# A change to a kernel

A Trainium2 kernel in Tile. Each change is traced through the code before it is run; then its result is given, and at the end why.

## The inputs

From the reference program:

~~~python
D_MODEL = 1024
BATCH = 1
SEQ = 256
DEPTH = 2
N_A_LAYERS = DEPTH // 2
N_B_LAYERS = DEPTH - N_A_LAYERS
N_DENSE_FFN = (DEPTH + 1) // 2
N_MOE_FFN = DEPTH // 2
RMS_EPS = 1e-6
ROPE_THETA = 500000.0
NEG_INF = -1e30
MLA_HEADS = 16
MLA_NOPE_DIM = 64
MLA_ROPE_DIM = 32
MLA_V_DIM = 64
MLA_Q_LORA = 384
MLA_KV_LORA = 256
MLA_QK_DIM = MLA_NOPE_DIM + MLA_ROPE_DIM
MLA_DOWN_DIM = MLA_Q_LORA + MLA_KV_LORA + MLA_ROPE_DIM
Q_BLOCK = 128
DSW_BRANCHES = ((128, 1), (512, 4), (2048, 16))
N_BR = len(DSW_BRANCHES)
DSW_HEADS = 16
DSW_HEAD_DIM = 64
DSW_ROT_DIM = DSW_HEAD_DIM // 4
DSW_WIDTH = DSW_HEADS * DSW_HEAD_DIM
DSW_BLOCK = 128
FFN_DIM = 2816
N_EXPERTS = 8
TOP_K = 2
EXPERT_DIM = 3584
kernel_name = "yoco_mla_dilated_moe_trunk"
_drawn_inputs = setup_inputs
def setup_inputs(seed: int = 0) -> dict:
    key = jax.random.key(seed)
    ks = iter(jax.random.split(key, 32))
    def w(shape, fan_in):
        return jax.random.normal(next(ks), shape, jnp.float32) * (fan_in ** -0.5)
    def gain(shape):
        return 1.0 + 0.05 * jax.random.normal(next(ks), shape, jnp.float32)
    x = jax.random.normal(next(ks), (BATCH, SEQ, D_MODEL), jnp.float32)
    offs = jax.random.randint(next(ks), (BATCH, 1), 0, 8192, dtype=jnp.int32)
    positions = offs + jnp.arange(SEQ, dtype=jnp.int32)[None, :]
    return {
        "x": x,
        "positions": positions,
        "norm_attn": gain((DEPTH, D_MODEL)),
        "norm_ffn": gain((DEPTH, D_MODEL)),
        "mla_w_down": w((N_A_LAYERS, D_MODEL, MLA_DOWN_DIM), D_MODEL),
        "mla_q_norm": gain((N_A_LAYERS, MLA_Q_LORA)),
        "mla_w_uq": w((N_A_LAYERS, MLA_Q_LORA, MLA_HEADS * MLA_QK_DIM), MLA_Q_LORA),
        "mla_kv_norm": gain((N_A_LAYERS, MLA_KV_LORA)),
        "mla_w_ukv": w((N_A_LAYERS, MLA_KV_LORA, MLA_HEADS * (MLA_NOPE_DIM + MLA_V_DIM)), MLA_KV_LORA),
        "mla_w_o": w((N_A_LAYERS, MLA_HEADS * MLA_V_DIM, D_MODEL), MLA_HEADS * MLA_V_DIM),
        "dsw_kv_norm": gain((D_MODEL,)),
        "dsw_w_kv": w((D_MODEL, 2 * N_BR * DSW_WIDTH), D_MODEL),
        "dsw_w_q": w((N_B_LAYERS, D_MODEL, N_BR * DSW_WIDTH), D_MODEL),
        "dsw_w_o": w((N_B_LAYERS, DSW_WIDTH, D_MODEL), DSW_WIDTH),
        "ffn_w_gate": w((N_DENSE_FFN, D_MODEL, FFN_DIM), D_MODEL),
        "ffn_w_up": w((N_DENSE_FFN, D_MODEL, FFN_DIM), D_MODEL),
        "ffn_w_down": w((N_DENSE_FFN, FFN_DIM, D_MODEL), FFN_DIM),
        "moe_router": w((N_MOE_FFN, D_MODEL, N_EXPERTS), D_MODEL),
        "moe_w_gate": w((N_MOE_FFN, N_EXPERTS, D_MODEL, EXPERT_DIM), D_MODEL),
        "moe_w_up": w((N_MOE_FFN, N_EXPERTS, D_MODEL, EXPERT_DIM), D_MODEL),
        "moe_w_down": w((N_MOE_FFN, N_EXPERTS, EXPERT_DIM, D_MODEL), EXPERT_DIM),
        "final_norm": gain((D_MODEL,)),
    }
def setup_inputs(seed=0):
    import zlib
    import numpy as np
    out = dict(_drawn_inputs(seed))
    spreads = {}
    factors = {}
    for name, (base, spread) in spreads.items():
        noise = np.random.default_rng([zlib.crc32(name.encode()), seed]).standard_normal(out[name].shape)
        drawn = base * np.exp(spread * noise) if base else spread * noise
        out[name] = __import__('jax').numpy.asarray(drawn.astype(out[name].dtype))
    for name, factor in factors.items():
        out[name] = (out[name] * factor).astype(out[name].dtype)
    return out
~~~

## The kernel

This version passes the check below. Parts that the changes do not touch are left out, as marked.

~~~python
import math
from collections import deque
from contextlib import ExitStack
import numpy as np
import concourse.bass as bass
import concourse.bacc as bacc
import concourse.tile as tile
from concourse import mybir
F32 = mybir.dt.float32
F32R = mybir.dt.float32r
BF16 = mybir.dt.bfloat16
I32 = mybir.dt.int32
AF = mybir.ActivationFunctionType
OP = mybir.AluOpType
AX = mybir.AxisListType
PSUM = bass.MemoryType.PSUM
P = 128
T = 256
NT = T // P
D = 1024
KD = D // P
EPS = 1e-6
THETA = 500000.0
NEG = -1e30
MLA_H, NOPE, ROPE, VD = 16, 64, 32, 64
QL, KVL = 384, 256
BR = ((128, 1), (512, 4), (2048, 16))
NBR, DH, HD, ROT = 3, 16, 64, 16
DK = T + P
FFN = 2816
FCH = [512] * 5 + [256]
FK = FFN // P
NE, ED = 8, 3584
EC = ED // 512
C_ID = 0
C_IOTA = 128
C_TIE = C_IOTA + 128
C_FREQ = C_TIE + 64
C_ROW = C_FREQ + 2
C_N = C_ROW + 1
HALVES = (slice(0, 512), slice(512, 1024))
def _constants():
    c = np.zeros((P, C_N), np.float32)
    i = np.arange(P)
    c[:, C_ID:C_ID + P] = np.eye(P)
    m = np.zeros((P, T + NT * DK), np.float32)
    m[:, P:T] = np.where(i[None] <= i[:, None], 0.0, NEG)
    tok = 4 * (np.arange(T) % 64) + np.arange(T) // 64
    for tt in range(NT):
        q = tok[tt * P:(tt + 1) * P]
        key = np.concatenate([np.tile(tok, (P, 1)), np.tile(q.reshape(2, 64).repeat(64, 0), (1, 2))], 1)
        br = np.zeros((P, DK), int)
        br[:64, T:], br[64:, T:] = np.repeat([1, 2], 64), np.repeat([2, 1], 64)
        window, dil = np.array(BR)[br].transpose(2, 0, 1)
        dist = q[:, None] - key
        ok = (dist >= 0) & (dist <= window) & (dist % dil == 0)
        m[:, T + tt * DK:T + (tt + 1) * DK] = np.where(ok, 0.0, NEG)
    c[:, C_IOTA:C_IOTA + P] = i[None]
    c[:, C_ROW] = i
    e = np.arange(NE)
    c[:, C_TIE:C_TIE + 64] = np.where(e[None] < e[:, None], 0.0, np.finfo(np.float32).tiny).reshape(1, 64)
    for j, (half, groups) in enumerate(((ROPE // 2, (0, ROPE // 2)), (ROT // 2, (0,)))):
        f = np.power(np.float32(THETA), -np.arange(half, dtype=np.float32) * np.float32(1.0 / half))
        for s in range(0, P, 64):
            for g in groups:
                c[s + g:s + g + half, C_FREQ + j] = -f
                c[s + 32 + g:s + 32 + g + half, C_FREQ + j] = f
    return c, m
RS, PS = 2048, 1024
RAW, RAW_MORE, HL = 5, 6, 5
WARM = 16
FTAIL = 4
class Stream:
    def __init__(self, nc):
        self.nc = nc
        self.tiles, self.pieces = [], []
        self.free = deque()
        self.raw, self.left = {}, {}
        self.n_dma = self.n_split = self.n_taken = 0
        self.ready = deque()
        self.halves = None
    def add(self, src, ks, n):
        i = len(self.tiles)
        self.tiles.append((src, sum(ks) * n))
        at = 0
        for k in ks:
            self.pieces.append((i, at, k, n))
            at += k * n
        self.left[i] = len(ks)
    def add_raw(self, pool, n, tag="raw"):
        self.free.extend([(pool, tag)] * n)
        self.load()
    def load(self):
        while self.n_dma < len(self.tiles) and self.free:
            src, n = self.tiles[self.n_dma]
            pool = self.free.popleft()
            t = pool[0].tile([P, RS], F32, name="raw", tag=pool[1])
            self.nc.sync.dma_start(t[:, :n], src)
            self.raw[self.n_dma] = (t, pool)
            self.n_dma += 1
    def split(self):
        if self.n_split >= len(self.pieces):
            return False
        i, at, k, n = self.pieces[self.n_split]
        if i not in self.raw:
            return False
        t, pool = self.raw[i]
        s = k * n
        wh = self.halves.tile([P, PS], F32R, name="wh")
        wl = self.halves.tile([P, PS], F32R, name="wl")
        self.nc.scalar.copy(wh[:, :s], t[:, at:at + s])
        self.nc.vector.tensor_sub(wl[:, :s], t[:, at:at + s], wh[:, :s].bitcast(F32))
        self.ready.append((wh, wl))
        self.n_split += 1
        self.left[i] -= 1
        if not self.left[i]:
            del self.raw[i]
            self.free.append(pool)
            self.load()
        return True
    def take(self):
        self.n_taken += 1
        while self.n_split < self.n_taken + HL - 2 and self.split():
            pass
        _, _, k, n = self.pieces[self.n_taken - 1]
        wh, wl = self.ready.popleft()
        return wh[:, :k * n].rearrange("p (k n) -> p k n", k=k), wl[:, :k * n].rearrange("p (k n) -> p k n", k=k), k
def rest_of_experts(nc, tc, a, h, x, over, psum, sb, ident):
    V, A, PE = nc.vector, nc.scalar, nc.tensor
    xT = sb.tile([P, KD, T], F32, name="xT")
    for tt in range(NT):
        for j in range(2):
            b = psum.tile([P, 512], F32, name="b4", tag="b4")
            for k in range(4):
                PE.transpose(b[:, k * P:(k + 1) * P], x[:, tt, (4 * j + k) * P:(4 * j + k + 1) * P], ident)
            V.tensor_copy(xT[:, 4 * j:4 * j + 4, tt * P:(tt + 1) * P], b.rearrange("p (k t) -> p k t", k=4))
    for e in range(NE):
        with tc.For_i(0, EC) as c:
            w = {}
            for nm in ("moe_gate", "moe_up", "moe_down"):
                w[nm] = sb.tile([P, 2, RS], F32, name=nm)
                nc.sync.dma_start(w[nm], a[nm][e, bass.ds(c, 1)].rearrange("c t p n -> p (c t) n"))
                w[nm] = w[nm].rearrange("p t n -> p (t n)")
            for tt in range(NT):
                ps = []
                for i, nm in enumerate(("moe_gate", "moe_up")):
                    b = psum.tile([P, 512], F32, name=f"b{i}", tag=f"b{i}")
                    for k in range(KD):
                        PE.matmul(b, xT[:, k, tt * P:(tt + 1) * P], w[nm][:, k * 512:(k + 1) * 512], start=k == 0, stop=k == KD - 1)
                    ps.append(b)
                sg = sb.tile([P, 512], F32, name="sg")
                A.activation(sg, ps[0], AF.Silu)
                V.tensor_mul(sg, ps[1], sg)
                b = psum.tile([P, 512], F32, name="b2", tag="b2")
                for k in range(4):
                    PE.transpose(b[:, k * P:(k + 1) * P], sg[:, k * P:(k + 1) * P], ident)
                hT = sb.tile([P, 512], F32, name="hT")
                A.copy(hT, b)
                for n in range(2):
                    b = psum.tile([P, 512], F32, name="b3", tag="b3")
                    for k in range(4):
                        PE.matmul(b, hT[:, k * P:(k + 1) * P], w["moe_down"][:, (4 * n + k) * 512:(4 * n + k + 1) * 512],
                                  start=k == 0, stop=k == 3)
                    y = h[:, tt, n * 512:(n + 1) * 512]
                    V.scalar_tensor_tensor(y, b, over[:, tt, e:e + 1], y, op0=OP.mult, op1=OP.add)
def build(nc, tc, ctx, a, out):
    def pool(stack, name, bufs=1, space=None):
        kw = {} if space is None else {"space": space}
        return stack.enter_context(tc.tile_pool(name=name, bufs=bufs, reuse_waits="tile", **kw))
    const = pool(ctx, "const")
    psum = pool(ctx, "psum", 1, PSUM)
    state = pool(ctx, "state")
    gains = pool(ctx, "gains")
    tiny = pool(ctx, "tiny", 3)
    V, A, G, PE = nc.vector, nc.scalar, nc.gpsimd, nc.tensor
    S = Stream(nc)
    def add_tiles(w, n):
        per, m = w.shape[2] // n, PS // n
        for t in range(w.shape[0]):
            S.add(w[t], [min(m, per - i) for i in range(0, per, m)], n)
    w = a["w_down_q"]
    for i in range(2):
        S.add(w[0, :, i * 2 * QL:(i + 1) * 2 * QL], [2], QL)
    add_tiles(w[1:], QL)
    add_tiles(a["w_down_kv"], 288)
    for g in range(4):
        add_tiles(a["w_uq"][g:g + 1], 384)
# ... lines 188 to 190 left out
    for n in FCH:
        for w in ("ffn_gate", "ffn_up"):
            add_tiles(a[w][t:t + KD * n // RS], n)
        t += KD * n // RS
    add_tiles(a["ffn_down"], D)
    for g in range(8):
# ... lines 197 to 200 left out
    for i, (e, c) in enumerate(order):
        add_tiles(a["moe_gate"][e, c], 512)
        add_tiles(a["moe_up"][e, c], 512)
        if i:
            add_tiles(a["moe_down"][order[i - 1]], 512)
    w = a["moe_down"][order[-1]]
    add_tiles(w[:1], 512)
    for i in range(2):
        S.add(w[1, :, i * D:(i + 1) * D], [2], 512)
    raw = pool(ctx, "raw", RAW)
    S.halves = pool(ctx, "halves", HL)
    late = pool(ctx, "raw_late", 2)
    xt_pool = pool(ctx, "xt", 1)
    mla = ExitStack()
    mw = pool(mla, "mla_work")
    h = state.tile([P, NT, D], F32, name="h")
    xs = a["x"].rearrange("(t p) d -> p t d", p=P)
    cst = const.tile([P, C_N], F32, name="cst")
    def gain(name, pl=None, tag=None):
        src = a["gain_" + name]
        t = gains.tile([P, D], F32, name="gain") if pl is None else pl.tile([P, src.shape[0]], F32, name=tag or "gain_" + name)
        n = src.shape[0]
        nc.sync.dma_start(t[:, :n], bass.AP(tensor=src.tensor, offset=src.offset, ap=[[0, P], [1, n]]))
        return t
    nc.sync.dma_start(h[:, 0], xs[:, 0])
    nc.sync.dma_start(cst[:, :P], a["cst"][:, :P])
    gT = mw.tile([P, KD], F32, name="gT")
    nc.sync.dma_start(gT, a["gains_T"][:, :KD])
    gT2 = const.tile([P, 2, KD], F32, name="gT2")
    S.add_raw(raw, 2)
    nc.sync.dma_start(h[:, 1], xs[:, 1])
    nc.sync.dma_start(cst[:, P:], a["cst"][:, P:])
    S.add_raw(raw, 1)
    def positions(j, work):
        t = work.tile([P, T], I32, name="pos")
        src = a["positions"]
        nc.sync.dma_start(t, bass.AP(tensor=src.tensor, offset=src.offset + j * T, ap=[[0, P], [1, T]]))
        return t
    pos = positions(0, mw)
    nc.sync.dma_start(gT2.rearrange("p g k -> p (g k)"), a["gains_T"][:, KD:])
    S.add_raw(raw, RAW - 3)
    rt = const.tile([P, KD, 2 * NE], F32R, name="rt")
    ident = cst[:, C_ID:C_ID + P]
    iota = cst[:, C_IOTA:C_IOTA + P]
    half = const.tile([P, 2], F32, name="half")
    V.memset(half, -0.5)
    def bank(i, w=512):
        return psum.tile([P, 512], F32, name=f"b{i}", tag=f"b{i}")
    def mm3(o, xh, xl, wh, wl, start, stop):
        PE.matmul(o, xl, wh, start=start, stop=False)
        PE.matmul(o, xh, wh, start=False, stop=False)
        PE.matmul(o, xh, wl, start=False, stop=stop)
    def split_to(hi, lo, src):
        return A.copy(hi, src), V.tensor_sub(lo, src, hi.bitcast(F32))
    def rms(src, n, junk, eps):
        ssq = tiny.tile([P, 1], F32, name="ssq")
        A.activation(junk, src, AF.Square, accum_out=ssq)
        ms = tiny.tile([P, 1], F32, name="ms")
        V.tensor_scalar(ms, ssq, 1.0 / n, eps, op0=OP.mult, op1=OP.add)
        r = tiny.tile([P, 1], F32, name="r")
        G.tensor_tensor(r, ms, half[:, :1], op=OP.pow)
        return r
    def scaled(o, src, r, g):
        V.scalar_tensor_tensor(o, src, r, g, op0=OP.mult, op1=OP.mult)
    def to_halves(x, hi, lo, tt, classes=1):
        n = P // classes
        if classes == 1:
            hi, lo = (t[:, :, tt * n:(tt + 1) * n] for t in (hi, lo))
        else:
            hi, lo = (t.rearrange("p k (c i) -> p k c i", c=classes)[..., tt * n:(tt + 1) * n] for t in (hi, lo))
            x = x.rearrange("p k (i c) -> p k c i", c=classes)
        return split_to(hi, lo, x)
    def to_T(src, xh, xl, tt, banks):
        for j, b in enumerate(banks):
            for k in range(4):
                PE.transpose(b[:, k * P:(k + 1) * P], src[:, (4 * j + k) * P:(4 * j + k + 1) * P], ident)
            ks = slice(4 * j, 4 * j + 4)
            to_halves(b.rearrange("p (k t) -> p k t", k=4), xh[:, ks], xl[:, ks], tt)
    def mean(ssq):
        ms = tiny.tile([P, 1], F32, name="ms")
        V.scalar_tensor_tensor(ms, ssq[:, :1], EPS, ssq[:, 1:], op0=OP.add, op1=OP.add)
        return ms
    def root(ms):
        r = tiny.tile([P, 1], F32, name="r")
        G.tensor_tensor(r, ms, half[:, :1], op=OP.pow)
        return r
    def square_of_h(tt, n, junk, ssq):
        A.activation(junk, h[:, tt, HALVES[n]], AF.Square, scale=1.0 / 32, accum_out=ssq[:, n:n + 1])
    def mean_of_h(tt, junks):
        ssq = tiny.tile([P, 2], F32, name="ssq2")
        for n, junk in enumerate(junks):
            square_of_h(tt, n, junk, ssq)
        return mean(ssq)
    def rms_of_h(tt, junk):
        return root(mean_of_h(tt, [junk[:, cols] for cols in HALVES]))
    def norm_T(g, dst, banks):
        with tc.high_priority():
            xn = xt_pool.tile([P, NT, D], F32, name="xn", tag="o")
            for tt in range(NT):
                r = rms_of_h(tt, xn[:, tt])
                for cols in HALVES:
                    scaled(xn[:, tt, cols], h[:, tt, cols], r, g[:, cols])
                to_T(xn[:, tt], *dst, tt, [bank(b) for b in banks[tt]])
    def gained_T(gains, banks, classes=1):
        x = xt_pool.tile([P, NT, KD, P], F32, name="xn", tag="o")
        parts = []
        with tc.high_priority():
            for tt in range(NT):
                for j, b in enumerate(banks[tt]):
                    b = bank(b)
                    for k in range(4):
                        PE.transpose(b[:, k * P:(k + 1) * P], h[:, tt, (4 * j + k) * P:(4 * j + k + 1) * P], ident)
                    parts.append((tt, slice(4 * j, 4 * j + 4), b.rearrange("p (k t) -> p k t", k=4)))
        after = ()
        for g, dst in gains:
            with ExitStack() as order:
                if after:
                    for i in after:
                        order.enter_context(tc.issue_after(i.ins))
                else:
                    order.enter_context(tc.high_priority())
                for tt, ks, b in parts:
                    V.tensor_mul(x[:, tt, ks], b, g[:, ks, None].to_broadcast([P, 4, P]))
                    after = to_halves(x[:, tt, ks], *(d[:, ks] for d in dst), tt, classes)
    def xt(name):
        return tuple(xt_pool.tile([P, KD, T], F32R, name=f"{name}{s}", tag=f"xa{s}") for s in "hl")
    def natural(x, k, tt):
        return x[:, k, tt * P:(tt + 1) * P]
    def of_halves(x, k, tt):
        return natural(x[k // 4], k % 4, tt)
    def proj(outs, xh, xl, kk, n, step=None, of=natural):
        c = 0
        while c < kk:
            wh, wl, k = S.take()
            for tt in range(NT):
                for i in range(k):
                    mm3(outs[tt][:, :n], of(xh, c + i, tt), of(xl, c + i, tt), wh[:, i], wl[:, i], c + i == 0, c + i == kk - 1)
            c += k
            if step:
                step()
    def proj_T(banks, xh, xl, kk, n, step=None, taken=()):
        c, m = 0, n // P
        taken = deque(taken)
        while c < kk:
            wh, wl, k = taken.popleft() if taken else S.take()
            for j in range(m):
                o = banks[j // 2][:, j % 2 * T:j % 2 * T + T]
# ... lines 348 to 357 left out
    def out_proj(oh, ol, kk, banks, tail, step):
        ws = []
        for c in range(kk):
            step(c)
            wh, wl, _ = S.take()
            ws.append((c, wh, wl))
            if c < kk - tail:
                out_mm(oh, ol, kk, banks, ws, range(NT))
                ws = []
        for tt in range(NT):
            for n in range(2):
                out_mm(oh, ol, kk, banks, ws, [tt], [n])
                with tc.high_priority():
                    V.tensor_add(h[:, tt, n * 512:(n + 1) * 512], banks[tt][n], h[:, tt, n * 512:(n + 1) * 512])
    def out_mm(oh, ol, kk, banks, ws, tts, ns=range(2)):
        for c, wh, wl in ws:
            for tt in tts:
                for n in ns:
                    mm3(banks[tt][n], oh[:, c, tt * P:(tt + 1) * P], ol[:, c, tt * P:(tt + 1) * P],
                        wh[:, 0, n * 512:(n + 1) * 512], wl[:, 0, n * 512:(n + 1) * 512], c == 0, c == kk - 1)
    bg = deque()
    def run(n=1):
        while bg and n > 0:
            bg.popleft()()
            n -= 1
    def swapped(o, src):
        for r in range(0, P, 32):
            A.copy(o[r:r + 32], src[r ^ 32:(r ^ 32) + 32])
    zero = mw.tile([P, 512], BF16, name="zero")
    V.memset(zero, 0.0)
    b = bank(7)
    for _ in range(WARM):
        PE.matmul(b, zero[:, :P], zero, start=True, stop=True)
    x0 = xt("x0")
    gained_T([(gT, x0)], ((4, 5), (6, 7)))
    junk = mw.tile([P, 512], F32, name="junk")
    r0, eps0 = [], []
    for tt in range(NT):
        ms = mean_of_h(tt, [junk, junk])
        eps0.append(mw.tile([P, 1], F32, name=f"eps{tt}"))
        V.tensor_scalar(eps0[tt], ms, EPS, None, op0=OP.mult)
        r0.append(root(ms))
    g_lora = gain("lora", mw)
    causal = mw.tile([P, T], F32, name="causal")
    nc.sync.dma_start(causal, a["masks"][:, :T])
    def angles(j, pos, co, si, work):
        ang = work.tile([P, T], F32, name="ang")
        ki = work.tile([P, T], I32, name="ki")
        kf = work.tile([P, T], F32, name="kf")
        V.tensor_copy(ang, pos)
        V.tensor_scalar(ang, ang, cst[:, C_FREQ + j:C_FREQ + j + 1], None, op0=OP.mult)
        V.tensor_scalar(ki, ang, 1.0 / (2 * math.pi), None, op0=OP.mult)
        V.tensor_copy(kf, ki)
        for part in (6.28125, 1.93500518798828125e-3, 3.01991598195675e-07):
            V.scalar_tensor_tensor(ang, kf, -part, ang, op0=OP.mult, op1=OP.add)
        V.tensor_scalar(ang, ang, 3.1415925, -3.1415925, op0=OP.min, op1=OP.max)
        V.tensor_scalar(co, ang, -1.0, None, op0=OP.mult)
        V.tensor_max(co, co, ang)
        V.tensor_scalar(co, co, -1.0, math.pi / 2, op0=OP.mult, op1=OP.add)
        A.activation(si, ang, AF.Sin)
        A.activation(co, co, AF.Sin)
    acos = mw.tile([P, T], F32, name="acos")
    asin = mw.tile([P, T], F32, name="asin")
    krp = mw.tile([P, NT, P], F32, name="krp")
    G.memset(krp, 0.0)
    kT2 = [mw.tile([P, 4, T], F32, name=f"kT{i}") for i in range(2)]
    cT = late.tile([P, RS], F32R, name="raw").rearrange("p (k t) -> p k t", k=KD)
    cqT = cT[:, :3], cT[:, 3:6]
    cT = late.tile([P, RS], F32R, name="raw").rearrange("p (k t) -> p k t", k=KD)
    ckvT = cT[:, :2], cT[:, 2:4]
    bq = [bank(0), bank(1)]
    proj(bq, *x0, KD, QL)
    angles(0, pos, acos, asin, mw)
    bkv = [bank(2), bank(3)]
    def lora(src, n, g, dst, b, tt):
        cn = mw.tile([P, QL], F32, name="cn", bufs=2)
        with tc.high_priority():
            r = rms(src, n, cn[:, :n], eps0[tt])
            scaled(cn[:, :n], src, r, g)
        return lambda: lora_T(cn, n, dst, b, tt)
    def lora_T(cn, n, dst, b, tt):
        k = n // P
        with tc.high_priority():
            for i in range(k):
                PE.transpose(b[:, i * P:(i + 1) * P], cn[:, i * P:(i + 1) * P], ident)
            split_to(dst[0][:, :, tt * P:(tt + 1) * P], dst[1][:, :, tt * P:(tt + 1) * P],
                     b[:, :n].rearrange("p (k t) -> p k t", k=k))
# ... lines 445 to 449 left out
    for tt in range(NT):
        later.append(lora(bkv[tt][:, :KVL], KVL, g_lora[:, QL:QL + KVL], ckvT, bank(4 + tt), tt))
        src = bkv[tt][:, KVL:KVL + ROPE].rearrange("p (s d) -> p s d", s=2)
        for at in (0, 64 + ROPE // 2):
# ... lines 454 to 456 left out
    def mla_turned(dsts, src):
        t = mw.tile([P, T], F32, name="turn", bufs=2)
        u = mw.tile([P, T], F32, name="turnu", bufs=2)
        swapped(u, src)
        V.tensor_mul(t, src, acos)
        V.tensor_mul(u, u, asin)
        for rows, dst in zip((slice(0, 64), slice(64, P)), dsts):
            V.tensor_add(dst, *(x[rows, None].to_broadcast([64, dst.shape[1], T]) for x in (t, u)))
    def keys_turned():
        b = bank(5)
        for tt in range(NT):
            PE.transpose(b[:, tt * P:(tt + 1) * P], krp[:, tt], ident)
        mla_turned([kT2[0][64:, j::2] for j in range(2)], b[:, :T])
        G.tensor_copy(kT2[1][64:], kT2[0][64:])
    bg.append(keys_turned)
    pj = [0]
    def next_bank():
        pj[0] = (pj[0] + 1) % 4
        return bank((0, 1, 2, 4)[pj[0]])
    oTh, oTl = (mw.tile([P, KD, T], F32R, name=f"oT{s}") for s in "hl")
    mla_scale = 1.0 / math.sqrt(NOPE + ROPE)
    qTs, kTs, vs = {}, {}, {}
    def softmax(pt, src, mask, scale, neg, sm):
        V.tensor_tensor_reduce(pt, src, mask, scale=-scale, scalar=1e30, op0=OP.add, op1=OP.min, accum_out=neg)
        A.activation(pt, pt, AF.Exp, bias=neg, scale=-1.0, accum_out=sm)
    def mla_pair(hg, pr):
        c = {}
        def scores():
# ... lines 485 to 491 left out
            neg = mw.tile([P, 4], F32, name="neg", bufs=4)
            sm = mw.tile([P, 4], F32, name="sm", bufs=4)
            pt = mw.tile([P, 2, 384], F32, name="pt", bufs=2)
            for s in range(2):
                for qt in range(NT):
                    n = (qt + 1) * P
                    m = causal[:, P:] if qt == 0 else causal
                    i = 2 * s + qt
                    softmax(pt[:, s, qt * P:qt * P + n], b[s][:, qt * P:qt * P + n], m, mla_scale,
                            neg[:, i:i + 1], sm[:, i:i + 1])
            c["pt"], c["sm"] = pt, sm
        def norm():
            rc = mw.tile([P, 4], F32, name="rc", bufs=4)
            V.reciprocal(rc, c["sm"])
            for s in range(2):
                for qt in range(NT):
                    n = (qt + 1) * P
                    i = 2 * s + qt
                    x = c["pt"][:, s, qt * P:qt * P + n]
                    V.tensor_scalar(x, x, rc[:, i:i + 1], None, op0=OP.mult)
        def trans(s):
            def go():
                b = bank(5)
                pt = c["pt"]
                for i, at in enumerate((0, 1, 2)):
                    PE.transpose(b[:, i * P:(i + 1) * P], pt[:, s, at * P:(at + 1) * P], ident)
                pT = mw.tile([P, 384], F32, name="pT", bufs=3)
                (A.copy if s else V.tensor_copy)(pT, b[:, :384])
                c[s] = pT
            return go
        def av():
            b = bank(3)
            for kt in range(NT):
                for s in range(2):
                    v = vs[hg][:, kt, 2 * pr + s]
                    if kt == 0:
                        PE.matmul(b[64 * s:64 * s + 64, :T], v, c[s][:, :T], start=True, stop=False)
                    else:
                        PE.matmul(b[64 * s:64 * s + 64, P:T], v, c[s][:, T:], start=False, stop=True)
            split_to(oTh[:, 2 * hg + pr], oTl[:, 2 * hg + pr], b[:, :T])
        return [scores, norm, trans(0), trans(1), av]
    def interleave(x, y, lag):
        o = []
        for i in range(max(len(x), len(y) + lag)):
            if i < len(x):
                o.append(x[i])
            if 0 <= i - lag < len(y):
                o.append(y[i - lag])
        return o
    for hg in range(4):
        qb = [next_bank(), next_bank()]
        proj_T(qb, *cqT, 3, 384)
        qTs[hg] = mw.tile([P, 4, T], F32, name="qT", bufs=2)
# ... lines 545 to 551 left out
        for tt in range(NT):
# ... lines 553 to 556 left out
        vs[hg] = mw.tile([P, NT, 4, VD], F32, name="v", bufs=2)
# ... lines 558 to 564 left out
    last = 5
    out_proj(oTh, oTl, KD, [[bank(0), bank(1)], [bank(2), bank(4)]], KD - last, lambda c: run(99 if c >= last else 2))
    mla.close()
    ffn = ExitStack()
    fw = pool(ffn, "ffn_work")
    g_ffn0 = gain("ffn0")
    x1 = xt("x1")
    norm_T(g_ffn0, x1, ((3, 5), (6, 7)))
    fT = tuple(fw.tile([P, FK, T], F32R, name=f"fT{s}") for s in "hl")
    turns = gains.tile([P, D], F32, name="gain")
# ... lines 575 to 577 left out
    for n in FCH:
        for i in range(2):
            b = [bank(2 * i), bank(2 * i + 1)][:n // 256 if f0 else 2]
            if f0:
                proj_T(b, *x1, KD, n, run)
            else:
                proj(b, *x1, KD, n, run)
            if not i:
                sg = []
                for j, t in enumerate(b):
                    sg.append(fw.tile([P, 512], F32, name=f"sg{j}"))
                    A.activation(sg[j], t, AF.Silu)
        hb = []
        for j, t in enumerate(b):
            hb.append(fw.tile([P, 512], F32, name=f"hb{j}", bufs=2))
            V.tensor_mul(hb[j], t, sg[j])
            if f0:
                k = slice(f0 + 2 * j, f0 + 2 * j + 2)
                split_to(fT[0][:, k], fT[1][:, k], hb[j].rearrange("p (k t) -> p k t", k=2))
        if not f0:
            bg.extend(lambda tt=tt, hb=hb: to_T(hb[tt], fT[0], fT[1], tt, [bank(4 + tt)]) for tt in range(NT))
            bg.append(lambda: angles(1, pos, dcos, dsin, fw))
        f0 += n // P
    out_proj(*fT, FK, [[bank(6), bank(7)], [bank(0), bank(1)]], FTAIL, lambda c: run())
    ffn.close()
    dsw = ExitStack()
    dx = pool(dsw, "dsw_x")
    xq = tuple(late.tile([P, RS], F32R, name="raw").rearrange("p (k t) -> p k t", k=KD) for _ in "hl")
    masks = dx.tile([P, NT * DK], F32, name="masks")
    nc.sync.dma_start(masks, a["masks"][:, T:])
    router = dx.tile([P, KD, NE], F32, name="router")
    nc.sync.dma_start(router.rearrange("p k e -> p (k e)"), a["router"])
    xkv = xt("xkv")
    gained_T([(gT2[:, 0], xkv), (gT2[:, 1], xq)], ((4, 5), (2, 3)), 4)
    rcol = dx.tile([P, NT], F32, name="rcol")
    rs = []
    for tt in range(NT):
        rs.append(dx.tile([P, P], F32, name=f"rs{tt}"))
        r = root(mean_of_h(tt, [bank(6), bank(7)]))
        V.tensor_copy(rs[tt], r.to_broadcast([P, P]))
    def factors():
        b = bank(3)
        for tt in range(NT):
            PE.matmul(b[:, :T].rearrange("p (c i) -> p c i", c=4)[..., tt * 32:tt * 32 + 32], rs[tt],
                      ident.rearrange("p (i c) -> p c i", c=4), start=True, stop=True)
        row = dx.tile([P, T], F32, name="row")
        V.tensor_copy(row, b[:, :T])
        for t in (dcos, dsin):
            V.tensor_mul(t, t, row)
        for tt in range(NT):
            PE.transpose(b[:, T + tt * P:T + (tt + 1) * P], row[:, tt * P:(tt + 1) * P], ident)
        V.tensor_copy(rcol, b[:, T:].rearrange("p (t n) -> p t n", t=NT)[:, :, 0])
    bg.append(factors)
    bg.append(lambda: split_to(rt[:, :, :NE], rt[:, :, NE:], router))
    dw = pool(dsw, "dsw_attn")
    oT = xt_pool.tile([P, KD, T], F32, name="oT1", tag="o")
    dsw_scale = 1.0 / math.sqrt(HD)
    rot = [0, 3]
    def rb():
        rot[0] ^= 1
        return bank(3 + rot[0])
    def next4():
        rot[1] = (rot[1] + 1) % 4
        return bank((0, 1, 2, 5)[rot[1]])
    def turned(nm, b0, b1):
        t = dw.tile([P, NBR, T], F32, name=f"d{nm}T", bufs=2)
        u = dw.tile([P, NBR, T], F32, name="dsw", bufs=2)
        parts = ((slice(0, 2), b0.rearrange("p (j t) -> p j t", j=2)), (slice(2, 3), b1[:, None, :T]))
        for js, b in parts:
            swapped(u[:, js], b)
            V.tensor_mul(t[:, js], b, dcos[:, None].to_broadcast([P, b.shape[1], T]))
        V.tensor_mul(u, u, dsin[:, None].to_broadcast([P, NBR, T]))
        V.tensor_add(t, t, u)
        hi, lo = (dw.tile([P, T], F32R, name=f"d{nm}T{x}", bufs=2) for x in "hl")
        split_to(hi, lo, t[:, 0])
        return t, hi, lo
    def dsw_pair(g):
        c = {"pt": {}, "pT": {}}
        qT, kT, v = qTs[g], kTs[g], vs[g]
        def scores(qt):
            def go():
                b = [bank(3), bank(4)] if g == 7 and qt else [bank(6), bank(7)]
                q = slice(qt * P, (qt + 1) * P)
                for n, (i, j) in enumerate(((2, 1), (1, 1), (1, 2))):
# ... lines 662 to 671 left out
                neg = dw.tile([P, 2], F32, name="neg", bufs=4)
                sm = dw.tile([P, 2], F32, name="sm", bufs=4)
                for s in range(2):
                    pt = dw.tile([P, DK], F32, name="dpt", bufs=6)
                    softmax(pt, b[s][:, :DK], masks[:, qt * DK:(qt + 1) * DK], dsw_scale, neg[:, s:s + 1], sm[:, s:s + 1])
                    c["pt"][qt, s] = pt
                rc = dw.tile([P, 2], F32, name="rc", bufs=4)
# ... lines 679 to 683 left out
        def trans(qt, s):
            def go():
                if s not in c["pT"]:
                    c["pT"][s] = dw.tile([P, 3, NT, P], F32, name="dpT", bufs=3)
                b = rb()
                for i in range(3):
                    PE.transpose(b[:, i * P:(i + 1) * P], c["pt"][qt, s][:, i * P:(i + 1) * P], ident)
                (A.copy if s else V.tensor_copy)(c["pT"][s][:, :, qt], b[:, :DK].rearrange("p (k q) -> p k q", k=3))
            return go
        def av():
            b = rb()
            rows = [slice(64 * s, 64 * s + 64) for s in range(2)]
            pT = c["pT"]
            for kt in range(NT):
                for s in range(2):
                    PE.matmul(b[rows[s], :T], v[:, kt, 0, s], pT[s][:, kt].rearrange("p a q -> p (a q)"), start=kt == 0, stop=False)
            for k in range(4):
                for s in range(2):
                    PE.matmul(b[rows[s], 64 * k:64 * k + 64], v[:, k // 2, 1 + k % 2, s], pT[s][:, 2, k // 2, rows[k % 2]],
                              start=False, stop=k == 3)
            A.copy(oT[:, g].rearrange("p (i c) -> p c i", c=4), b[:, :T].rearrange("p (c i) -> p c i", c=4))
        return [scores(0), scores(1), trans(0, 0), trans(0, 1), trans(1, 0), trans(1, 1), av]
    qTs, kTs, vs = {}, {}, {}
    for g in range(8):
        for nm, x, dsts in (("k", xkv, kTs), ("q", xq, qTs)):
            b = [next4(), next4()]
            proj_T(b, *x, KD, 384, run)
            dsts[g] = turned(nm, *b)
        b = [next4(), next4()]
        proj(b, *xkv, KD, 384, run)
        vs[g] = dw.tile([P, NT, 3, 2, HD], F32, name="dv", bufs=2)
        for tt in range(NT):
            t, f = vs[g][:, tt], b[tt][:, :384].rearrange("p (b s d) -> p b s d", b=NBR, s=2)
            r = rcol[:, tt:tt + 1]
            V.tensor_scalar(t[:64, :2], f[:64, :2], r[:64], None, op0=OP.mult)
            V.tensor_scalar(t[64:, ::2], f[64:, :2], r[64:], None, op0=OP.mult)
            A.activation(t[64:, 1], f[:64, 2], AF.Copy, scale=r[:64])
            A.activation(t[:64, 2], f[64:, 2], AF.Copy, scale=r[64:])
        bg.extend(dsw_pair(g))
    S.add_raw(late, 2)
    oTh, oTl = xt("oT")
    def step(c):
        if c >= last:
            run(99)
        split_to(oTh[:, c], oTl[:, c], oT[:, c])
        run(2)
    out_proj(oTh, oTl, KD, [[bank(0), bank(1)], [bank(2), bank(5)]], KD - last, step)
    dsw.close()
    moe = ExitStack()
    g_ffn1 = gain("ffn1")
    ms = pool(moe, "moe_state")
    work = ExitStack()
    S.add_raw(pool(work, "raw_more", RAW_MORE), RAW_MORE)
    mo = pool(work, "moe_work")
    for x in "hl":
        S.add_raw(xt_pool, 1, f"xa{x}")
    comb = ms.tile([P, NT, NE], F32, name="comb")
    over = ms.tile([P, NT, NE], F32, name="over")
    posx = ms.tile([P, NT, NE], F32, name="posx")
    most = ms.tile([P, 1], I32, name="most")
    early = mo.tile([P, 2 * P], F32, name="oh")
    trib, oneb = (early[:, i * 64:(i + 1) * 64].bitcast(BF16) for i in range(2))
    V.tensor_scalar(trib, iota, cst[:, C_ROW:C_ROW + 1], None, op0=OP.is_gt)
    V.memset(oneb, 1.0)
    rw = pool(work, "route")
    tie = cst[:, C_TIE:C_TIE + 64].rearrange("p (e j) -> p e j", e=NE)
    xnT = tuple([mo.tile([P, 4, T], F32R, name=f"xg{s}", bufs=2) for _ in range(2)] for s in "hl")
    xr = xt_pool.tile([P, NT, D], F32, name="xr", tag="o")
    lg = rw.tile([P, NT, NE], F32, name="lg")
    sel = rw.tile([P, NT, NE], F32, name="sel")
    selb = rw.tile([P, NT, NE], BF16, name="selb")
    urgent = tc.high_priority()
    urgent.__enter__()
    for tt in range(NT):
        r = rms_of_h(tt, xr[:, tt])
        for cols in HALVES:
            scaled(xr[:, tt, cols], h[:, tt, cols], r, g_ffn1[:, cols])
    for tt in range(NT):
        for j in range(2):
            to_T(xr[:, tt, j * 512:(j + 1) * 512], xnT[0][j], xnT[1][j], tt, [bank(((3, 4), (6, 7))[tt][j])])
        b = bank((5, 3)[tt])
        for k in range(KD):
# ... lines 766 to 769 left out
        rank = rw.tile([P, NE], F32, name="rank")
# ... lines 771 to 785 left out
    mf = rw.tile([P, 1], F32, name="mf")
# ... lines 787 to 789 left out
    def weights_of_experts():
        m1 = rw.tile([P, NT], F32, name="m1")
        V.tensor_reduce(m1, lg, axis=AX.X, op=OP.max)
        ex = rw.tile([P, NT, NE], F32, name="ex")
# ... lines 794 to 796 left out
        den = rw.tile([P, NT], F32, name="den")
        V.tensor_reduce(den, ex, axis=AX.X, op=OP.add)
        V.reciprocal(den, den)
        V.tensor_mul(comb, ex, den[:, :, None].to_broadcast([P, NT, NE]))
        V.tensor_scalar(over, posx, P - 0.5, None, op0=OP.is_gt)
        V.tensor_mul(over, over, comb)
    xg, ohT = {}, {}
    def slots(e):
        oh = mo.tile([P, NT * P], F32R, name="oh").rearrange("p (t s) -> p t s", t=NT)
        for tt in range(NT):
            V.tensor_scalar(oh[:, tt], iota, posx[:, tt, e:e + 1], None, op0=OP.is_equal)
        return oh
    def slots_T(e, oh):
        b = bank(4)
        for tt in range(NT):
            PE.transpose(b[:, tt * P:(tt + 1) * P], oh[:, tt].bitcast(F32), ident)
        ohT[e] = mo.tile([P, T], F32R, name="ohT", bufs=2)
        A.copy(ohT[e], b[:, :T])
    def gather(e, oh):
        xg[e] = [mo.tile([P, KD, P], F32R, name=f"xg{s}", bufs=2) for s in "hl"]
        for j in range(2):
            b = bank(4 + j)
            for i in range(4):
                for tt in range(NT):
                    PE.matmul(b[:, i * P:(i + 1) * P], xr[:, tt, (4 * j + i) * P:(4 * j + i + 1) * P], oh[:, tt].bitcast(F32),
                              start=tt == 0, stop=tt == NT - 1)
            split_to(xg[e][0][:, 4 * j:4 * j + 4], xg[e][1][:, 4 * j:4 * j + 4], b.rearrange("p (k s) -> p k s", k=4))
    def scatter(e, n, src, last):
        if last:
            ye = mo.tile([P, 2, 512], F32R, name="xgh", bufs=2)
        else:
            ye = gains.tile([P, 2, 512], F32R, name="gain")
        x, _ = split_to(ye[:, 0], ye[:, 1], src)
        if last:
            with tc.issue_after(x.ins):
                final_half(0)
        for tt in range(NT):
            b = bank(4 + tt)
            for i in range(2):
                PE.matmul(b, ohT[e][:, tt * P:(tt + 1) * P], ye[:, i], start=i == 0, stop=i == 1)
            x = h[:, tt, HALVES[n]]
            V.scalar_tensor_tensor(x, b, comb[:, tt, e:e + 1], x, op0=OP.mult, op1=OP.add)
    def hidden_T(e, c):
        if (e, c) == order[-1]:
            return tuple(mo.tile([P, KD, P], F32R, name=f"xg{s}", bufs=2)[:, :4] for s in "hl")
        if c and c % 2 == 0:
            t = gains.tile([P, 2, 4, P], F32R, name="gain")
            return t[:, 0], t[:, 1]
        return tuple(mo.tile([P, 4, P], F32R, name=f"hT{s}") for s in "hl")
    def half_proj(b, x):
        c = 0
        while c < KD:
            wh, wl, k = S.take()
            for i in range(k):
                mm3(b, x[0][:, c], x[1][:, c], wh[:, i], wl[:, i], c == 0, c == KD - 1)
                c += 1
    fin = {}
    def final_half(n):
        if not fin:
            mine = [x for x in S.free if x[0] in (raw, late)]
            for nm in ("gain", "o", "junk"):
                pl, tag = mine.pop(0)
                fin[nm] = pl.tile([P, RS], F32, name="raw", tag=tag).rearrange("p (t d) -> p t d", t=NT)
            src = a["gain_final"]
            nc.sync.dma_start(fin["gain"][:, 0], bass.AP(tensor=src.tensor, offset=src.offset, ap=[[0, P], [1, D]]))
            fin["ssq"] = ms.tile([P, NT, 2], F32, name="fin_ssq")
        for tt in range(NT):
            square_of_h(tt, n, fin["junk"][:, tt, HALVES[n]], fin["ssq"][:, tt])
            (V if n else G).tensor_mul(fin["o"][:, tt, HALVES[n]], h[:, tt, HALVES[n]], fin["gain"][:, 0, HALVES[n]])
    def down(e, c, hT, bb, then=int):
        for n in range(2):
            if n:
                then()
            for kt in range(0, 4, 2):
                wh, wl, _ = S.take()
                for i in range(2):
                    mm3(bb[n], hT[0][:, kt + i], hT[1][:, kt + i], wh[:, i], wl[:, i], c + kt + i == 0, c == EC - 1 and kt + i == 3)
            if c == EC - 1:
                bg.append(lambda n=n: scatter(e, n, bb[n], e == NE - 1 and n))
                if e == NE - 1:
                    run(99)
    gb = [bank(0), bank(1)]
    proj(gb, *xnT, KD, 512, of=of_halves)
    gh = [mo.tile([P, NT, 512], F32R, name=f"xg{s}", bufs=2) for s in "hl"]
    for tt in range(NT):
# ... lines 882 to 885 left out
    for tt in range(NT):
# ... lines 887 to 891 left out
    for e in range(NE):
        for c in range(EC):
# ... lines 894 to 896 left out
            sg = mo.tile([P, 512], F32, name="msg", bufs=1)
# ... lines 898 to 901 left out
            V.tensor_mul(sg, ub, sg)
            if (e, c) == (0, 2):
                weights_of_experts()
            def turn():
                b = bank(3)
                for i in range(4):
                    PE.transpose(b[:, i * P:(i + 1) * P], sg[:, i * P:(i + 1) * P], ident)
                split_to(hT[0], hT[1], b.rearrange("p (k t) -> p k t", k=4))
            hT = hidden_T(e, c)
            if prev:
                if prev[1] == 0:
                    bbs[prev[0]] = [bank(6), bank(7)]
                down(*prev, bbs[prev[0]], turn)
            else:
                turn()
            prev = (e, c, hT)
            if c == 3 and e + 1 < NE:
                oh = slots(e + 1)
                gather(e + 1, oh)
                slots_T(e + 1, oh)
    down(*prev, bbs[prev[0]])
    work.close()
    many = nc.values_load(most[0:1, 0:1], min_val=0, max_val=T)
    with tc.If(many > P):
        rest = ExitStack()
        rest_of_experts(nc, tc, a, h, xr, over, psum, pool(rest, "rest"), ident)
        rest.close()
        final_half(0)
    final_half(1)
    moe.close()
    od = out.rearrange("(t p) d -> p t d", p=P)
    for tt in range(NT):
        r = root(mean(fin["ssq"][:, tt]))
        x, y = (fin["o"][:, tt, cols] for cols in HALVES)
        A.activation(x, x, AF.Copy, scale=r)
        A.dma_start(od[:, tt, HALVES[0]], x)
        V.tensor_scalar(y, y, r, None, op0=OP.mult)
        nc.sync.dma_start(od[:, tt, HALVES[1]], y)
def _rows(w, n, per):
    kk, nn = w.shape
    return w.reshape(kk // P // per, per, P, nn // n, n).transpose(3, 0, 2, 1, 4).reshape(nn // n, kk // P // per, P, per * n)
def _inputs(x, positions, norm_attn, norm_ffn, mla_w_down, mla_q_norm, mla_w_uq, mla_kv_norm, mla_w_ukv, mla_w_o,
            dsw_kv_norm, dsw_w_kv, dsw_w_q, dsw_w_o, ffn_w_gate, ffn_w_up, ffn_w_down, moe_router, moe_w_gate,
            moe_w_up, moe_w_down, final_norm):
    n = {}
    n["x"] = x[0]
    n["positions"] = np.stack([positions.reshape(T), positions.reshape(64, 4).T.reshape(T)])
    n["cst"], n["masks"] = _constants()
    n["gains_T"] = np.concatenate([g.reshape(KD, P).T for g in (norm_attn[0], dsw_kv_norm, norm_attn[1])], 1)
    n["gain_ffn0"], n["gain_ffn1"] = norm_ffn[0], norm_ffn[1]
    n["gain_lora"] = np.concatenate([mla_q_norm[0], mla_kv_norm[0]])
# ... lines 953 to 964 left out
    n["dsw_wo"] = _rows(dsw_w_o[0], D, 2)[0]
    for nm, w in (("ffn_gate", ffn_w_gate[0]), ("ffn_up", ffn_w_up[0])):
        cuts = np.cumsum([0] + FCH)
        n[nm] = np.concatenate([_rows(w[:, lo:hi], hi - lo, RS // (hi - lo))[0] for lo, hi in zip(cuts, cuts[1:])])
    n["ffn_down"] = _rows(ffn_w_down[0], D, 2)[0]
    turned = np.concatenate([np.arange(ROT // 2), np.arange(ROT, 40), np.arange(ROT // 2, ROT), np.arange(40, HD)])
    def heads(w, cols=slice(None)):
        w = w.reshape(D, NBR, 8, 2, HD)[..., cols].transpose(0, 2, 1, 3, 4).reshape(D, NBR * DH * HD)
        return _rows(w, 384, 4)
    kv = dsw_w_kv.reshape(D, 2, NBR * DH * HD)
    n["dsw_k"], n["dsw_v"], n["dsw_q"] = heads(kv[:, 0], turned), heads(kv[:, 1]), heads(dsw_w_q[0], turned)
    for nm, w in (("moe_gate", moe_w_gate), ("moe_up", moe_w_up)):
        n[nm] = np.stack([_rows(w[0, e], 512, 4) for e in range(NE)])
    n["moe_down"] = moe_w_down[0].reshape(NE, EC, 4, P, 2, 512).transpose(0, 1, 4, 3, 2, 5).reshape(NE, EC, 2, P, RS)
    return n
def kernel(**inputs):
    from concourse.bass_utils import run_bass_kernel_spmd
    arrays = {k: np.ascontiguousarray(v) for k, v in _inputs(**{k: np.asarray(v) for k, v in inputs.items()}).items()}
    nc = bacc.Bacc("TRN2", target_bir_lowering=False, num_devices=1)
    aps = {k: nc.dram_tensor(k, v.shape, mybir.dt.from_np(v.dtype), kind="ExternalInput").ap() for k, v in arrays.items()}
    out = nc.dram_tensor("out", (T, D), F32, kind="ExternalOutput").ap()
    with tile.TileContext(nc) as tc, ExitStack() as ctx:
        build(nc, tc, ctx, aps, out)
    r = run_bass_kernel_spmd(nc, [arrays], core_ids=[0])
    return r.results[0]["out"].reshape(1, T, D)
~~~

## The check

Each version is built for the chip and then run in the instruction-level simulator with its race detector on. The run must end, and the outputs must be finite and agree with the reference within bounds. A version can fail by a data race, a semaphore race, a deadlock, NaN or inf, wrong values, a read of memory that it has not written, or a refusal by the build. The simulator fills memory that was never written with NaN and refuses most reads of bytes that still belong to an earlier tile. Tile gives a tile its slot at its first write; tiles of one tag take their slots in the order in which the code first writes them, while other ready work may be reordered; a deadlock over slots is found when the kernel is built.

## Change 1, to the kernel above

~~~diff
--- before.py
+++ after.py
@@ -67,7 +67,7 @@
                 c[s + 32 + g:s + 32 + g + half, C_FREQ + j] = f
     return c, m
 RS, PS = 2048, 1024
-RAW, RAW_MORE, HL = 5, 6, 5
+RAW, RAW_MORE, HL = 6, (1, 4), 5
 WARM = 16
 FTAIL = 4
 class Stream:
@@ -125,7 +125,7 @@
         _, _, k, n = self.pieces[self.n_taken - 1]
         wh, wl = self.ready.popleft()
         return wh[:, :k * n].rearrange("p (k n) -> p k n", k=k), wl[:, :k * n].rearrange("p (k n) -> p k n", k=k), k
-def rest_of_experts(nc, tc, a, h, x, over, psum, sb, ident):
+def rest_of_experts(nc, tc, a, h, x, over, psum, sb, raw, ident):
     V, A, PE = nc.vector, nc.scalar, nc.tensor
     xT = sb.tile([P, KD, T], F32, name="xT")
     for tt in range(NT):
@@ -138,15 +138,18 @@
         with tc.For_i(0, EC) as c:
             w = {}
             for nm in ("moe_gate", "moe_up", "moe_down"):
-                w[nm] = sb.tile([P, 2, RS], F32, name=nm)
-                nc.sync.dma_start(w[nm], a[nm][e, bass.ds(c, 1)].rearrange("c t p n -> p (c t) n"))
-                w[nm] = w[nm].rearrange("p t n -> p (t n)")
+                src = a[nm][e, bass.ds(c, 1)].rearrange("c t p n -> p (c t) n")
+                w[nm] = [raw.tile([P, RS], F32, name="raw") if nm == "moe_gate" else sb.tile([P, RS], F32, name=f"{nm}{i}")
+                         for i in range(2)]
+                for t in range(2):
+                    nc.sync.dma_start(w[nm][t], src[:, t])
             for tt in range(NT):
                 ps = []
                 for i, nm in enumerate(("moe_gate", "moe_up")):
                     b = psum.tile([P, 512], F32, name=f"b{i}", tag=f"b{i}")
                     for k in range(KD):
-                        PE.matmul(b, xT[:, k, tt * P:(tt + 1) * P], w[nm][:, k * 512:(k + 1) * 512], start=k == 0, stop=k == KD - 1)
+                        PE.matmul(b, xT[:, k, tt * P:(tt + 1) * P], w[nm][k // 4][:, k % 4 * 512:k % 4 * 512 + 512],
+                                  start=k == 0, stop=k == KD - 1)
                     ps.append(b)
                 sg = sb.tile([P, 512], F32, name="sg")
                 A.activation(sg, ps[0], AF.Silu)
@@ -159,7 +162,7 @@
                 for n in range(2):
                     b = psum.tile([P, 512], F32, name="b3", tag="b3")
                     for k in range(4):
-                        PE.matmul(b, hT[:, k * P:(k + 1) * P], w["moe_down"][:, (4 * n + k) * 512:(4 * n + k + 1) * 512],
+                        PE.matmul(b, hT[:, k * P:(k + 1) * P], w["moe_down"][n][:, k * 512:(k + 1) * 512],
                                   start=k == 0, stop=k == 3)
                     y = h[:, tt, n * 512:(n + 1) * 512]
                     V.scalar_tensor_tensor(y, b, over[:, tt, e:e + 1], y, op0=OP.mult, op1=OP.add)
@@ -390,10 +393,9 @@
         PE.matmul(b, zero[:, :P], zero, start=True, stop=True)
     x0 = xt("x0")
     gained_T([(gT, x0)], ((4, 5), (6, 7)))
-    junk = mw.tile([P, 512], F32, name="junk")
     r0, eps0 = [], []
     for tt in range(NT):
-        ms = mean_of_h(tt, [junk, junk])
+        ms = mean_of_h(tt, [bank(2), bank(3)])
         eps0.append(mw.tile([P, 1], F32, name=f"eps{tt}"))
         V.tensor_scalar(eps0[tt], ms, EPS, None, op0=OP.mult)
         r0.append(root(ms))
@@ -600,6 +602,7 @@
         f0 += n // P
     out_proj(*fT, FK, [[bank(6), bank(7)], [bank(0), bank(1)]], FTAIL, lambda c: run())
     ffn.close()
+    S.add_raw(pool(ctx, "raw_dsw", RAW_MORE[0]), RAW_MORE[0])
     dsw = ExitStack()
     dx = pool(dsw, "dsw_x")
     xq = tuple(late.tile([P, RS], F32R, name="raw").rearrange("p (k t) -> p k t", k=KD) for _ in "hl")
@@ -733,7 +736,7 @@
     g_ffn1 = gain("ffn1")
     ms = pool(moe, "moe_state")
     work = ExitStack()
-    S.add_raw(pool(work, "raw_more", RAW_MORE), RAW_MORE)
+    S.add_raw(pool(work, "raw_more", RAW_MORE[1]), RAW_MORE[1])
     mo = pool(work, "moe_work")
     for x in "hl":
         S.add_raw(xt_pool, 1, f"xa{x}")
@@ -853,7 +856,7 @@
     fin = {}
     def final_half(n):
         if not fin:
-            mine = [x for x in S.free if x[0] in (raw, late)]
+            mine = [x for x in S.free if x[0] is raw]
             for nm in ("gain", "o", "junk"):
                 pl, tag = mine.pop(0)
                 fin[nm] = pl.tile([P, RS], F32, name="raw", tag=tag).rearrange("p (t d) -> p t d", t=NT)
@@ -924,7 +927,7 @@
     many = nc.values_load(most[0:1, 0:1], min_val=0, max_val=T)
     with tc.If(many > P):
         rest = ExitStack()
-        rest_of_experts(nc, tc, a, h, xr, over, psum, pool(rest, "rest"), ident)
+        rest_of_experts(nc, tc, a, h, xr, over, psum, pool(rest, "rest"), late, ident)
         rest.close()
         final_half(0)
     final_half(1)
~~~

### Trace

1. The hunks, in the diff's order.
 - Constants: `RAW` 5→6 (pool `raw`), and `RAW_MORE` becomes the tuple `(1, 4)`.
 - `rest_of_experts`: new parameter `raw`. Each weight becomes two `[P, RS]` tiles; gate takes them from the passed pool under tag `raw`, up and down from `sb`. DMAs and matmul indices are halved to match.
 - MLA: the SBUF tile `junk` is removed, and squares go to `bank(2)` and `bank(3)`.
 - After `ffn.close()`: new pool `raw_dsw` in `ctx`, one slot given to the stream.
 - MoE: `raw_more` has 4 slots.
 - `final_half`: `mine` is filtered to `raw` only.
 - The call passes `late`.

2. Uses of the constants. `RAW` sizes `pool(ctx, "raw", RAW)` and is fed as 2, 1 and `RAW - 3` = 3, so 6 entries meet 6 slots. `RAW_MORE` is used only as `[0]` = 1 and `[1]` = 4, each time for both the pool size and the entry count. The MoE total is 6 + 1 + 4 = 11, equal to the former 5 + 6.

3. Does the space hold? Bytes per partition, tiles padded to 32 B, against about 208 KiB.
 - Base: const 1312 + 64 + 512 + 32 = 1920; h 8192; gain 4096; tiny 4 tags × 3 × 32 = 384; raw 6 × 8192 = 49152; halves 10 × 4096 = 40960; late 16384; xt 3 × 8192 = 24576. Sum 145664, leaving about 67,200.
 - MLA printed tiles: gT 32, pos 1024, g_lora 2560, causal 1024, ang/ki/kf 3072, acos/asin 2048, krp 1024, kT0/kT1 8192, cn 3072, turn/turnu 4096, oT pair 16384, neg/sm/rc 384, pt 6144, pT 4608, qT 8192, v 4096, zero 1024, eps 64. Sum 67040, so about 130 are left. With `junk` still there it would have been 2048 over; its removal pays. The left-out lines 445–449, 454–456, 485–491, 545–551 and 558–564 might allocate more; that is not visible.

4. Space of the other phases.
 - FFN: fT 45056, sg 4096, hb 8192, angle tiles 3072, possibly pos 1024: 61440 of about 67,200.
 - Dilated phase: `raw_dsw` leaves about 59,000. dx is 3072 + 256 + 32 + 1024 + 1024 = 5408. dw is dkT/dqT 12288, u 6144, hi/lo 8192, small 384, dpt 9216, dpT 9216, dv 6144 = 51584. Sum 56992, with about 2,000 left.
 - MoE: 145664 + 8192 + 32768 = 186624, the same total as 11 slots before; the tiles behind it are unchanged.
 - Rest: base 145664 + 8192, state about 256, xT 8192, four weight tiles 32768, sg and hT 4096: 199168. Fits.

5. Banks 2 and 3 as scratch. `A.activation(junk, h[...], AF.Square, ..., accum_out=...)` now writes 512 fp32 = 2048 B, one bank, from ScalarE. The Trainium skill's PSUM page lets ScalarE write 4-byte dtypes there, and `accum_out` stays in SBUF `ssq2`. `mean_of_h` iterates the list, and each whole tile is 512 wide like `HALVES[n]`. Could a tile collide? `bank()` is called afresh for each tt, so tag b2 sees: junk of tt 0, junk of tt 1, then `bkv[0]`; b3 sees the same with `bkv[1]`. Earlier users are `bank(7)` for the warm-up and banks 4–7 in `gained_T`. Each scratch tile has one writer, after which it is released, and `proj(bq, ...)` uses banks 0 and 1. No writer of b2 needs a later holder of b2, so no cycle forms. ScalarE's squares and PE's `bkv` writes never hold the same bank without the tile release between them.

6. Does the bits state matter after ScalarE wrote bank 2? The first `bkv` matmul group starts with `start` at `c + i == 0`, which clears the bits and overwrites; the squares left there are not added in.

7. `raw_dsw`, first trip. `S.add_raw` appends one entry and calls `load()`, which may issue a DMA into bytes that `ffn_work` held (the region directly behind `xt`, so part of fT). That DMA waits for the last readers of fT, the `out_proj(*fT, ...)` matmuls. Could those need a load queued behind it on sync? Every `take()` in `out_proj` pops halves whose split requires `i in self.raw`, so its DMA was written earlier. The wait points only backwards. The pool joins `ctx` after mla and ffn closed and before dsw opens, so stack order holds, and it stays open while the stream runs to the end.

8. Middle and last trips of the stream. `split()` reads `self.raw[i]` and returns its own pool entry with `self.free.append(pool)`. So the extra slot changes only how far ahead loads run; pieces are still taken in `n_split` order. `late` joins by `S.add_raw(late, 2)` after `xq`'s last projection, as before. `raw_more` still closes at `work.close()`, after the last `down` took every piece.

9. Can `mine.pop(0)` run out? The first `final_half(0)` runs in `scatter` with `last`, that is e = 7, n = 1, after the loop in `down` has taken the final pieces. `n_split` then equals the piece count, every tile's `left` is 0, and all six `raw` entries are in `free`. Three are popped, and their tiles wait only for earlier `raw` tiles' splits. Entries are `(pool, tag)`, so `x[0] is raw` compares pools.

10. Is `late` free inside the `If`? The stream's late tiles have all been split, and `fin` no longer draws from `late`. Each loop trip takes two `raw`-tag tiles from `late`'s two slots; both are read by that trip's gate matmuls and then released, so the next expert finds two. Could the default tag differ from `raw`? `xq` is allocated from `late` with `name="raw"` and no tag, the same form; were it another tag, `late` would grow by 16384 and already hold that tag.

11. Indices in the rest path. Gate k = 0, 3, 4, 7: old columns 0, 1536, 2048, 3584; new tile 0 at 0 and 1536, tile 1 at 0 and 1536. Each tile has 2048 columns, so the same bytes are meant. Down: old (4n + k) × 512, new tile n at k × 512, equal. `src` is `[P, 2, RS]`, and `src[:, t]` is `[P, RS]`, matching each tile. All six halves are written by DMA before their matmuls.

12. Weighing. No printed access is unordered or unwritten. The riskiest new placement is the MLA phase with `RAW` at 6: about 130 bytes remain by the printed tiles, closed by the removal of `junk`, with left-out lines as the residual chance of a refusal. The riskiest new access is the fin tiles' draw, closed by `self.free.append(pool)` for all six `raw` entries before `final_half(0)`. The forecast is a pass.

Verdict before the run: it passes the check (chance of passing: 87 in 100).

### Result

The version passed the check.

## Why change 1 passed

A near version deadlocked:

~~~text
DeadlockException: Deadlock detected!
Tile raw_15265 (needed by I-15253, BassTileLoopBlock from kernel.py::138) is waiting for a slot of tag 'raw' (without tag= or offset=, a tile's tag is its name) of pool 'raw' (bufs=6); only 3 of that tag's slots are held (by raw_15190, raw_15191, raw_15192), but this control-flow block can't start until as many are free as its body uses.
If the tiles on a line above must be live at the same time, raise bufs= for their tag or give some of them another tag.
  line 988, in kernel: with tile.TileContext(nc) as tc, ExitStack() as ctx:
~~~

From that version to this one:

~~~diff
--- before.py
+++ after.py
@@ -140,5 +140,6 @@
             for nm in ("moe_gate", "moe_up", "moe_down"):
                 src = a[nm][e, bass.ds(c, 1)].rearrange("c t p n -> p (c t) n")
-                w[nm] = [raw.tile([P, RS], F32, name="raw") for _ in range(2)]
+                w[nm] = [raw.tile([P, RS], F32, name="raw") if nm == "moe_gate" else sb.tile([P, RS], F32, name=f"{nm}{i}")
+                         for i in range(2)]
                 for t in range(2):
                     nc.sync.dma_start(w[nm][t], src[:, t])
@@ -856,5 +857,5 @@
     def final_half(n):
         if not fin:
-            mine = [x for x in S.free if x[0] in (raw, late)]
+            mine = [x for x in S.free if x[0] is raw]
             for nm in ("gain", "o", "junk"):
                 pl, tag = mine.pop(0)
@@ -927,5 +928,5 @@
     with tc.If(many > P):
         rest = ExitStack()
-        rest_of_experts(nc, tc, a, h, xr, over, psum, pool(rest, "rest"), raw, ident)
+        rest_of_experts(nc, tc, a, h, xr, over, psum, pool(rest, "rest"), late, ident)
         rest.close()
         final_half(0)
~~~

The easiest place to break was the `If` in front of `final_half(1)`. The `fin` tiles ("gain", "o", "junk") are first written before it and used again after it, so their slots stay held across the `For_i` in `rest_of_experts`. The deciding rule comes from the message: the control-flow block "can't start until as many are free as its body uses".

In the near version all three weights took two tiles each from pool `raw`, six of tag 'raw', which has bufs=6. Three were held by raw_15190 to raw_15192; the message does not name their origin, but `fin[nm] = pl.tile([P, RS], F32, name="raw", tag=tag)` makes the three `fin` tiles the likely holders. Six free slots could never exist, and the build found it.

In this version only "moe_gate" uses the passed pool, which is now `late`: two tiles for two slots. "moe_up" and "moe_down" go to `sb`. `mine = [x for x in S.free if x[0] is raw]` keeps `fin` out of `late`, so both its slots are free. A `fin` tile in `late` would block the body in the same way (not run).

On a chip. No chip run of this version is shown, and a pass in the simulator leaves that open.

The trace in hindsight. Step 10 decided it: `late` has two slots, the body takes two 'raw' tiles, and `fin` no longer draws from `late`. It reasons trip by trip and does not state the block-wide rule, but its count meets that rule. Step 3 is false where it says that with `junk` the MLA phase "would have been 2048 over": 67040 + 2048 = 69088, against about 67,200, is about 1,900 over. Steps 3 and 4 rest partly on left-out lines; step 7's "part of fT" is a guess at placement. The pass settles the space doubt and the draw in step 9.

To carry over. When a change moves the tiles of a loop body inside an `If` to another pool, count the slots of that tag held across the block by tiles used again after it, and, where the body uses no more tiles of that tag than its `bufs`, check that the body's whole count is still free.
